# A change to a kernel

A Trainium2 kernel in Tile. Each change is traced through the code before it is run; then its result is given, and at the end why.

## The inputs

From the reference program:

~~~python
D_MODEL = 1024
BATCH = 1
SEQ = 256
DEPTH = 2
N_MIXERS = 2
SB_HEADS = 16
SB_HEAD_DIM = D_MODEL // SB_HEADS
Q_BLOCK = 128
D_RNN = (D_MODEL * 5) // 4
LRU_BLOCKS = 10
LRU_BLOCK_W = D_RNN // LRU_BLOCKS
CONV_W = 4
LRU_C = 8.0
D_FF = ((8 * D_MODEL // 3 + 127) // 128) * 128
N_SUB = 3
MACARON_W = 0.5
EPS = 1e-6
N_SB_LAYERS = (DEPTH + 1) // 2
N_LRU_LAYERS = DEPTH // 2
kernel_name = "hybrid_stickbreak_rglru_macaron_adaln"
_drawn_inputs = setup_inputs
def setup_inputs(seed: int = 0) -> dict:
    key = jax.random.key(seed)
    ks = jax.random.split(key, 24)
    D = D_MODEL
    f32 = jnp.float32
    nrm = lambda k, shape, s: jax.random.normal(k, shape, f32) * s
    x = nrm(ks[0], (BATCH, SEQ, D), 1.0)
    c = nrm(ks[1], (BATCH, D), 1.0)
    mod_w = nrm(ks[2], (DEPTH, D, N_SUB * 3 * D), 0.2 * D ** -0.5)
    mod_b = nrm(ks[3], (DEPTH, N_SUB * 3 * D), 0.05)
    norm_g = 1.0 + nrm(ks[4], (DEPTH, N_SUB, D), 0.02)
    ffn_w_gu = nrm(ks[5], (DEPTH, 2, D, 2 * D_FF), D ** -0.5)
    ffn_w_down = nrm(ks[6], (DEPTH, 2, D_FF, D), D_FF ** -0.5)
    sb_w_qkv = nrm(ks[7], (N_SB_LAYERS, D, 3 * D), D ** -0.5)
    sb_w_o = nrm(ks[8], (N_SB_LAYERS, D, D), D ** -0.5)
    lru_w_in = nrm(ks[9], (N_LRU_LAYERS, D, 2 * D_RNN), D ** -0.5)
    lru_conv_w = nrm(ks[10], (N_LRU_LAYERS, CONV_W, D_RNN), CONV_W ** -0.5)
    lru_conv_b = nrm(ks[11], (N_LRU_LAYERS, D_RNN), 0.02)
    lru_w_r = nrm(ks[12], (N_LRU_LAYERS, LRU_BLOCKS, LRU_BLOCK_W, LRU_BLOCK_W), LRU_BLOCK_W ** -0.5)
    lru_b_r = nrm(ks[13], (N_LRU_LAYERS, D_RNN), 0.1)
    lru_w_i = nrm(ks[14], (N_LRU_LAYERS, LRU_BLOCKS, LRU_BLOCK_W, LRU_BLOCK_W), LRU_BLOCK_W ** -0.5)
    lru_b_i = nrm(ks[15], (N_LRU_LAYERS, D_RNN), 0.1)
    a_c = jax.random.uniform(ks[16], (N_LRU_LAYERS, D_RNN), f32, 0.9, 0.999)
    a0 = a_c ** (1.0 / LRU_C)
    lru_lambda = jnp.log(a0) - jnp.log1p(-a0)
    lru_w_out = nrm(ks[17], (N_LRU_LAYERS, D_RNN, D), D_RNN ** -0.5)
    final_norm_g = 1.0 + nrm(ks[18], (D,), 0.02)
    return {"x": x, "c": c, "mod_w": mod_w, "mod_b": mod_b, "norm_g": norm_g,
            "ffn_w_gu": ffn_w_gu, "ffn_w_down": ffn_w_down,
            "sb_w_qkv": sb_w_qkv, "sb_w_o": sb_w_o,
            "lru_w_in": lru_w_in, "lru_conv_w": lru_conv_w, "lru_conv_b": lru_conv_b,
            "lru_w_r": lru_w_r, "lru_b_r": lru_b_r, "lru_w_i": lru_w_i, "lru_b_i": lru_b_i,
            "lru_lambda": lru_lambda, "lru_w_out": lru_w_out, "final_norm_g": final_norm_g}
def setup_inputs(seed=0):
    import zlib
    import numpy as np
    out = dict(_drawn_inputs(seed))
    spreads = {}
    factors = {'lru_b_r': 8.0, 'lru_b_i': 3.405, 'final_norm_g': 2.909}
    for name, (base, spread) in spreads.items():
        noise = np.random.default_rng([zlib.crc32(name.encode()), seed]).standard_normal(out[name].shape)
        drawn = base * np.exp(spread * noise) if base else spread * noise
        out[name] = __import__('jax').numpy.asarray(drawn.astype(out[name].dtype))
    for name, factor in factors.items():
        out[name] = (out[name] * factor).astype(out[name].dtype)
    return out
~~~

## The kernel

This version passes the check below. Parts that the changes do not touch are left out, as marked.

~~~python
from contextlib import ExitStack
import concourse.bass as bass
import concourse.tile as tile
from concourse import mybir
from concourse._compat import with_exitstack
F32 = mybir.dt.float32
F32R = mybir.dt.float32r
BF16 = mybir.dt.bfloat16
AF = mybir.ActivationFunctionType
ALU = mybir.AluOpType
# ... lines 11 to 17 stand in the diff
NF = DFF // P
DR = 1280
NR = DR // P
NB = NR // 2
S = 384
# ... lines 23 to 26 left out
CH = 2048
# ... lines 28 to 30 left out
OFF_MB = OFF_NG + 6 * KD
OFF_FG = OFF_MB + 2 * 9 * KD
OFF_CW = OFF_FG + KD
OFF_CB = OFF_CW + 4 * NR
OFF_BR = OFF_CB + NR
OFF_BI = OFF_BR + NR
OFF_LAM = OFF_BI + NR
NPAR = OFF_LAM + NR
# ... lines 39 to 47 left out
CELL = P
class Space:
    def __init__(self, name, cells, view, prev=()):
        self.name, self.cells, self.view, self.prev = name, cells, view, prev
        self.queue, self.head, self.live = [], 0, 0
# ... lines 53 to 55 left out
    def fit(self, n):
        best = None
        for a in range(self.cells - n + 1):
            part = self.free[a : a + n]
# ... lines 60 to 67 left out
class Buf:
    def __init__(self, space=None, n=1, ap=None, name=""):
        self.space, self.n, self.fixed, self.name = space, n, ap, name
        self.at, self.uses, self.hist, self.all = None, 0, {}, []
    def __call__(self):
        return self.fixed if self.fixed is not None else self.space.view(self.at, self.n)
# ... lines 74 to 78 left out
class Program:
# ... lines 80 to 82 left out
    def op(self, eng, cost, fn, r=(), w=(), after=(), table=None):
        o = Op()
        o.eng, o.cost, o.fn, o.table = eng, cost, fn, table
# ... lines 86 to 90 left out
        for acc, write in ((r, False), (w, True)):
# ... lines 92 to 132 left out
    def schedule(self):
# ... lines 134 to 149 left out
        table = None
        order = []
# ... lines 152 to 166 left out
        while len(order) < len(ops):
# ... lines 168 to 190 left out
            t, _, o = best
            cand[o.eng].remove(o)
            if o.table is not None and o.table != table:
                t = max(t, free["ACT"] + TABLE_NS)
                table = o.table
            o.start, o.end = t, t + o.cost
            free[o.eng] = o.end
            for b in o.allocs:
                sp = b.space
# ... lines 200 to 204 left out
            for b in o.bufs:
                b.uses -= 1
                if b.uses == 0 and b.space is not None:
                    sp = b.space
# ... lines 209 to 214 left out
                else:
                    b.rel = max(getattr(b, "rel", 0.0), o.end + 120.0)
            for s, data in o.succ:
                s.left -= 1
                s.ready = max(s.ready, o.end + self.lag(o, s, data))
                if not s.left:
                    cand[s.eng].append(s)
            order.append(o)
        return sorted(order, key=lambda o: o.start)
def c_act(n, psum=False, ptr=0):
    return (51.0 if psum else 93.0) + 0.8333 * n + 93.0 * ptr
# ... lines 226 to 232 stand in the diff
def trunk(ctx, tc, xT, cb, par, modw, gu0, gu, wdn, qk, wv, wo, win, wri, wout, out):
    nc = tc.nc
    act, dve, pe, pool, sp = nc.scalar, nc.vector, nc.tensor, nc.gpsimd, nc.sync
    ctx.enter_context(tc.manual_schedule())
    pr = Program()
    const = ctx.enter_context(tc.tile_pool(name="const", bufs=1))
    psum = ctx.enter_context(tc.tile_pool(name="ps", bufs=1, space=PSUM))
    def f32(ap):
        return ap.bitcast(F32)
    def ring(name, n, cols, dt=F32, pl=const):
        tiles = [pl.tile([P, cols], dt, tag=f"{name}{i}", name=f"{name}{i}") for i in range(n)]
        return Space(name, n, lambda at, _: tiles[at]), tiles
    banks, _ = ring("bank", 8, 512, pl=psum)
    banks.exclusive = True
    rawr, _ = ring("raw", 3, CH)
# ... lines 248 to 261 stand in the diff
    def new_phase(r_cells, f_cells):
        k = len(phases)
        prev = phases[-1]["spaces"] if phases else ()
        ph = {"size": (r_cells, f_cells)}
        def view(which):
            def v(at, n):
                enter(k)
                return phase["tiles"][which][:, at * CELL : (at + n) * CELL]
            return v
        ph["spaces"] = tuple(
            Space(f"ph{k}{n}", c, view(i), prev) for i, (n, c) in enumerate((("r", r_cells), ("f", f_cells))))
        phases.append(ph)
        return ph["spaces"]
    def enter(k):
# ... lines 276 to 281 left out
        pl = st.enter_context(tc.tile_pool(name=f"ph{k}", bufs=1, reuse_waits="tile"))
        tiles = []
        for n, c, dt in zip("rf", phases[k]["size"], (F32R, F32)):
            tiles.append(pl.tile([P, c * CELL], dt, name=f"arena{n}{k}") if c else None)
        phase.update(tiles=tiles, stack=st, now=k)
    def fixed(name, cols, dt=F32):
        return const.tile([P, cols], dt, tag=name, name=name)
    x = [Buf(ap=fixed(f"x{d}", T)) for d in range(KD)]
    cact = Buf(ap=fixed("cact", D))
    pars = Buf(ap=fixed("pars", NPAR))
    eps_t = fixed("eps", 1)
# ... lines 293 to 303 stand in the diff
        pool.memset(t[:, 0:4], 0.0)
    tri = fixed("tri", P, F32R)
# ... lines 306 to 312 stand in the diff
    psp = Buf(ap=fixed("psp", NR))
    def col(off, n=1):
        return pars()[:, off : off + n]
    def dma(dst, src, n, w):
        return pr.op("DMA", c_dma(n), lambda: sp.dma_start(dst(), src), w=w)
    def A(o, i, f, n, r, w, table=None, psum=False, ptr=0, after=(), **kw):
        def fn():
            act.activation(o(), i(), f, **{k: (v() if callable(v) else v) for k, v in kw.items()})
        return pr.op("ACT", c_act(n, psum, ptr), fn, r, w, after, table)
    def V(fn, n, r, w, cost=None):
        return pr.op("DVE", cost or c_dve(n), fn, r, w)
    def load(src, n, name):
        raw = Buf(rawr, name=f"raw_{name}")
        dma(lambda: raw()[:, :n], src, n, [raw])
        res = []
        for a in range(0, n, HALF):
            m = min(n - a, HALF)
            h, lo = Buf(whr, name=f"wh_{name}"), Buf(wlr, name=f"wl_{name}")
            def fh(h=h, a=a, m=m):
                act.activation(h()[:, :m], raw()[:, a : a + m], AF.Copy)
            def fl(h=h, lo=lo, a=a, m=m):
                dve.tensor_tensor(lo()[:, :m], raw()[:, a : a + m], f32(h()[:, :m]), ALU.subtract)
            pr.op("ACT", c_act(m), fh, [raw], [h])
            V(fl, m, [raw, h], [lo])
            res.append((h, lo))
        return res
    class Acc:
        def __init__(self, name):
            self.b = Buf(banks, name=name)
            self.started = False
        def group(self, part, o, w, wc, xs, xc, stop, parts=(None,), passes=(0, 1, 2)):
            b = self.b
            start = not self.started
            self.started = True
            wh, wl = w
            xh, xl = xs
            def fn():
                seq = ((wh, xh), (wh, xl), (wl, xh))
                for n, i in enumerate(passes):
                    u, v = seq[i]
                    pe.matmul(o(b()), wc(u()), xc(v()), start=start and n == 0, stop=stop and n == len(passes) - 1,
                              skip_group_check=True)
            n = xs_n[0]
            rd = [wh, wl] + [(t, q) for t in (xh, xl) for q in parts]
            if not start:
                rd.append((b, "start"))
            wr = [(b, part)] + ([(b, "start")] if start else [])
            return pr.op("PE", c_mm(n, len(passes)), fn, rd, wr)
    xs_n = [T]
# ... lines 362 to 370 stand in the diff
        if key not in mraw:
            mraw[key] = Buf(ap=fixed(f"mr{l}{s}{w}", KD))
            mfin[key] = Buf(ap=fixed(f"mf{l}{s}{w}", KD))
        m = mraw[key]
# ... lines 375 to 382 stand in the diff
        rr = [(m, t) for t in range(t0, t0 + n)]
        ww = [(f, t) for t in range(t0, t0 + n)]
        mi = lambda: m()[:, t0 : t0 + n]
        fo = lambda: f()[:, t0 : t0 + n]
        if w == 0:
            V(lambda: dve.tensor_tensor(fo(), mi(), col(b, n), ALU.add), n, rr + [pars], ww)
            return
        V(lambda: dve.tensor_tensor(mi(), mi(), col(b, n), ALU.add), n, rr + [pars], rr)
        if w == 1:
            g = OFF_NG + (l * 3 + s) * KD + t0
            V(lambda: dve.scalar_tensor_tensor(fo(), mi(), 1.0, col(g, n), ALU.add, ALU.mult), n, rr + [pars], ww)
        else:
            wt = MAC if s != 1 else 1.0
            V(lambda: dve.tensor_scalar(fo(), mi(), 1.0, wt, ALU.add, ALU.mult), n, rr, ww)
    def mods(l, s, ws):
        for w in ws:
# ... lines 399 to 512 stand in the diff
        V(lambda: dve.tensor_tensor(y[1](), a(), f32(y[0]()), ALU.subtract), n, [a, y[0]], [y[1]])
    def ffn(l, s, nxt, hook):
# ... lines 515 to 559 stand in the diff
        V(lambda: dve.tensor_scalar(nlam(), col(OFF_LAM, NR), -1.0, 0.0, ALU.mult, ALU.max), NR, [pars], [nlam])
# ... lines 561 to 567 stand in the diff
        def v_mm(fp, tb):
# ... lines 569 to 575 stand in the diff
                acc.started = True
# ... lines 577 to 585 stand in the diff
            b = acc.b
            y = Buf(R, 4, name=f"vh{fp}"), Buf(R, 4, name=f"vl{fp}")
            rd = [(b, 0), (b, 1)]
            A(y[0], b, AF.Copy, 512, rd, [y[0]], psum=True)
# ... lines 590 to 684 stand in the diff
        def tail(c):
            hook(8 + c)
            if c == 0:
                values(6)
                sums(7)
# ... lines 690 to 706 stand in the diff
            for tap in range(1, 4):
                V(lambda tap=tap: dve.scalar_tensor_tensor(c(), xb()[:, 1 + tap : 1 + tap + T],
                                                           col(OFF_CW + tap * NR + n), c(), ALU.mult, ALU.add), T,
                  [xb, pars, c], [c])
            y = Buf(R, 2, name=f"ch{n}"), Buf(R, 2, name=f"cl{n}")
            split(y, c, T)
            return y
        def gates(n, y):
            acc = Acc(f"ri{n}")
# ... lines 716 to 719 left out
            for g in range(2):
                c0 = (n % 4) * 256 + g * P
                group(acc, (g, 0), lambda b, g=g: b[:, g * T : (g + 1) * T], w[0],
                      lambda u, c0=c0: u[:, c0 : c0 + P], y, lambda v: v, T, True)
            b = acc.b
            r = rr[n] = Buf(F, 2, name=f"r{n}")
            i = Buf(sgr)
            sig.append(A(r, lambda: b()[:, :T], AF.Sigmoid, T, [(b, (0, 0)), pars], [r], table="sig", psum=True, ptr=1,
                         bias=lambda: col(OFF_BR + n)))
            sig.append(A(i, lambda: b()[:, T:], AF.Sigmoid, T, [(b, (1, 0)), pars], [i], table="sig", psum=True, ptr=1,
                         bias=lambda: col(OFF_BI + n)))
            t = th[n] = Buf(F, 2, name=f"th{n}")
# ... lines 732 to 762 stand in the diff
        for n in range(NR):
            r, t = rr[n], th[n]
            exps.append(A(r, r, AF.Exp, T, [r, nsp], [r], table="exp", ptr=1, scale=lambda n=n: nsp()[:, n : n + 1],
                          after=sig))
            q = Buf(ar)
            A(q, r, AF.Square, T, [r], [q])
            V(lambda q=q, t=t: dve.scalar_tensor_tensor(t(), q(), 1.0, t(), ALU.add, ALU.mult), T, [q, t], [t])
        for n in range(NR):
            r, t, c = rr[n], th[n], xc[n]
            sqs.append(A(t, t, AF.Sqrt, T, [t], [t], table="sqrt", after=exps))
            V(lambda c=c, t=t: dve.tensor_tensor(c(), c(), t(), ALU.mult), T, [c, t], [c])
            V(lambda c=c, t=t, r=r: dve.tensor_tensor_scan(t(), r(), c(), 0.0, ALU.mult, ALU.add), T, [c, r], [t])
        for n in range(NR):
            g, t = gt[n], th[n]
            A(g, g, AF.Gelu_apprx_tanh, T, [g], [g], table="gelu", after=sqs)
            a = Buf(ar)
            V(lambda a=a, g=g, t=t: dve.tensor_tensor(a(), t(), g(), ALU.mult), T, [t, g], [a])
            y = Buf(R, 2, name=f"yh{n}"), Buf(R, 2, name=f"yl{n}")
# ... lines 781 to 806 stand in the diff
        1: [(i, (0, 2, 1), i) for i in range(KD)] + [(i + 4, (0, 2, 0), i) for i in range(KD)],
        2: [(i, (0, 2, 2), i) for i in range(KD)] + [(4 + 2 * i, (1, 0, 1), i) for i in range(KD)]
        + [(6 + 2 * i, (1, 0, 0), i) for i in range(KD)] + [(8 + 2 * i, (1, 0, 2), i) for i in range(KD)]
# ... lines 810 to 814 left out
    def hook(ph):
        left = sorted(plan[ph], key=lambda e: e[0])
        def fn(pos):
            while left and left[0][0] <= pos:
                _, key, t = left.pop(0)
                mod_tile(*key, t)
                if t == KD - 1:
                    mod_final(*key)
        return fn
    ffn(0, 0, (0, 1), hook(0))
    attention(0, 1, (0, 2), hook(1))
    ffn(0, 2, (1, 0), hook(2))
# ... lines 827 to 832 stand in the diff
    load_after, now, last = {}, None, None
    for o in acts:
        if o.table is None:
            continue
        if o.table != now:
            load_after.setdefault(last, []).append(o.table)
            now = o.table
# ... lines 840 to 847 left out
def _layout(i):
    import numpy as np
    def cols(v):
# ... lines 851 to 859 left out
    gu = i["ffn_w_gu"].reshape(4, KD, P, 2, NF, P)
# ... lines 861 to 874 left out
def kernel(**inputs):
# ... lines 876 to 881 left out
    for name in _INS:
        a = laid[name]
        arrays[f"in_{name}"] = a
        args.append(nc.dram_tensor(f"in_{name}", a.shape, mybir.dt.from_np(a.dtype), kind="ExternalInput").ap())
    args.append(nc.dram_tensor("out_0", (P, KD, T), F32, kind="ExternalOutput").ap())
# ... lines 887 to 891 left out
~~~

## The check

Each version is built for the chip and then run in the instruction-level simulator with its race detector on. The run must end, and the outputs must be finite and agree with the reference within bounds. A version can fail by a data race, a semaphore race, a deadlock, NaN or inf, wrong values, a read of memory that it has not written, or a refusal by the build. The simulator fills memory that was never written with NaN and refuses most reads of bytes that still belong to an earlier tile. Tile gives a tile its slot at its first write; tiles of one tag take their slots in the order in which the code first writes them, while other ready work may be reordered; a deadlock over slots is found when the kernel is built.

## Change 1, to the kernel above

~~~diff
--- before.py
+++ after.py
@@ -11,7 +11,7 @@
 PSUM = bass.MemoryType.PSUM
 P = 128
 T = 256
-TH = 128
+TX = T + 2
 D = 1024
 KD = D // P
 DFF = 2816
@@ -226,7 +226,7 @@
 def c_dve(n):
     return 68.0 + 1.042 * n
 def c_mm(n, passes=3):
-    return passes * (n / 2.4 + 2.6)
+    return passes * (max(n, 256) / 2.4 + 2.5)
 def c_dma(n):
     return n * P * 4 / 360.0 + 20.0
 @with_exitstack
@@ -248,14 +248,15 @@
     modr, _ = ring("rawm", 3, D)
     whr, _ = ring("wh", 7, HALF, F32R)
     wlr, _ = ring("wl", 7, HALF, F32R)
-    hxr, _ = ring("hx", 16, T, F32R)
-    sqr, _ = ring("sq", 4, TH)
-    ssqr, _ = ring("ssq", 3, TH)
-    rmsr, _ = ring("rms", 2, TH)
-    rstr, _ = ring("rst", 3, TH)
-    hpr, _ = ring("hpre", 4, TH)
+    hxr, _ = ring("hx", 20, TX, F32R)
+    sqr, _ = ring("sq", 2, T)
+    ssqr, _ = ring("ssq", 2, T)
+    rmsr, _ = ring("rms", 1, T)
+    rstr, _ = ring("rst", 1, T)
+    hpr, _ = ring("hpre", 3, T)
+    bcr, _ = ring("bc", 2, 2)
     sgr, _ = ring("sg", 3, T)
-    ar, _ = ring("a", 3, T)
+    ar, at = ring("a", 3, T)
     xbr, xbt = ring("xb", 2, T + 4)
     phase = {"tiles": None, "stack": None, "now": -1}
     phases = []
@@ -293,11 +294,11 @@
     pool.memset(eps_t, EPS)
     ones = fixed("ones", P)
     pool.memset(ones, 1.0)
-    tri32 = fixed("tri32", P)
+    tri32 = at[0][:, :P]
     pool.affine_select(tri32, ones, [[-1, P]], ALU.is_ge, 0.0, base=0, channel_multiplier=1)
-    mask = fixed("mask", S)
+    mask = fixed("mask", 2 * S)
     pool.memset(mask, 0.0)
-    for o in (0, 256):
+    for o in (0, T, 2 * T, 2 * T + P):
         pool.affine_select(mask[:, o : o + P], mask[:, o : o + P], [[1, P]], ALU.is_gt, NEG,
                            base=0, channel_multiplier=-1)
     for t in xbt:
@@ -306,7 +307,6 @@
     dve.tensor_copy(tri, tri32)
     one_r = fixed("one_r", P, F32R)
     dve.tensor_copy(one_r, ones)
-    junk = fixed("junk", D, BF16)
     lam = Buf(ap=fixed("lam", NR))
     nlam = Buf(ap=fixed("nlam", NR))
     nsp = Buf(ap=fixed("nsp", NR))
@@ -362,9 +362,6 @@
     def group(acc, part, o, w, wc, xs, xc, n, stop, parts=(None,)):
         xs_n[0] = n
         return acc.group(part, o, w, wc, xs, xc, stop, parts)
-    ALLC = slice(None)
-    def hs(h):
-        return slice(h * TH, (h + 1) * TH)
     mraw, mfin = {}, {}
     def mod_tile(l, s, w, t):
         key = (l, s, w)
@@ -375,8 +372,8 @@
         raw = Buf(modr)
         dma(raw, modw[l, (s * 3 + w) * KD + t], D, [raw])
         def fn():
-            dve.scalar_tensor_tensor(junk, raw(), 1.0, cact(), ALU.mult, ALU.mult, accum_out=m()[:, t : t + 1])
-        V(fn, D, [raw, cact], [(m, t)])
+            dve.scalar_tensor_tensor(raw(), raw(), 1.0, cact(), ALU.mult, ALU.mult, accum_out=m()[:, t : t + 1])
+        V(fn, D, [raw, cact], [raw, (m, t)])
     def mod_final(l, s, w, t0=0, n=KD):
         m, f = mraw[l, s, w], mfin[l, s, w]
         b = OFF_MB + (l * 9 + s * 3 + w) * KD + t0
@@ -399,114 +396,114 @@
             for t in range(KD):
                 mod_tile(l, s, w, t)
             mod_final(l, s, w)
-    ssq, hcur = {}, {}
-    def add_square(gen, d, h):
-        xi = lambda: x[d]()[:, hs(h)]
+    ssq, hcur, gcur = {}, {}, {}
+    def add_square(gen, d):
         if d == 0:
-            q = ssq[gen, h] = Buf(ssqr)
-            A(q, xi, AF.Square, TH, [(x[d], h)], [q])
+            q = ssq[gen] = Buf(ssqr)
+            A(q, x[d], AF.Square, T, [x[d]], [q])
             return
         q = Buf(sqr)
-        A(q, xi, AF.Square, TH, [(x[d], h)], [q])
+        A(q, x[d], AF.Square, T, [x[d]], [q])
         if d < KD - 1:
-            a = ssq[gen, h]
-            V(lambda: dve.tensor_tensor(a(), a(), q(), ALU.add), TH, [q, a], [a])
+            a = ssq[gen]
+            V(lambda: dve.tensor_tensor(a(), a(), q(), ALU.add), T, [q, a], [a])
         else:
-            ssq[gen, h] = (ssq[gen, h], q)
-    def rstd(gen, h):
-        a, q = ssq.pop((gen, h))
+            ssq[gen] = (ssq[gen], q)
+    def rstd(gen):
+        a, q = ssq.pop(gen)
         b = Buf(banks)
-        pr.op("PE", c_mm(TH, 4), lambda: pe.matmul(b()[:, :TH], ones, a(), start=True, stop=False), [a], [b])
-        pr.op("PE", c_mm(TH, 4), lambda: pe.matmul(b()[:, :TH], ones, q(), start=False, stop=True), [q, b], [b])
+        pr.op("PE", c_mm(T, 4), lambda: pe.matmul(b()[:, :T], ones, a(), start=True, stop=False), [a], [b])
+        pr.op("PE", c_mm(T, 4), lambda: pe.matmul(b()[:, :T], ones, q(), start=False, stop=True), [q, b], [b])
         r = Buf(rmsr)
-        A(r, lambda: b()[:, :TH], AF.Sqrt, TH, [b], [r], table="sqrt", psum=True, ptr=1, bias=eps_t, scale=1.0 / D)
+        A(r, lambda: b()[:, :T], AF.Sqrt, T, [b], [r], table="sqrt", psum=True, ptr=1, bias=eps_t, scale=1.0 / D)
         o = Buf(rstr)
-        V(lambda: dve.reciprocal(o(), r()), TH, [r], [o], cost=70 + 6.27 * TH)
+        V(lambda: dve.reciprocal(o(), r()), T, [r], [o], cost=70 + 6.27 * T)
         return o
-    def h_tiles(gen):
-        hcur[gen] = [(Buf(hxr), Buf(hxr)) for _ in range(KD)]
-        return hcur[gen]
-    def norm_chunk(gen, d, h, q):
-        l, s = gen
-        hp = Buf(hpr)
-        gs, sh = mfin[l, s, 1], mfin[l, s, 0]
-        hh, hl = hcur[gen][d]
+    def scaled(gen, d):
+        gs, sh = mfin[gen + (1,)], mfin[gen + (0,)]
+        hi, lo = Buf(hxr), Buf(hxr)
+        gcur.setdefault(gen, []).append((hi, lo))
         c = slice(d, d + 1)
-        V(lambda: dve.scalar_tensor_tensor(hp(), x[d]()[:, hs(h)], gs()[:, c], q(), ALU.mult, ALU.mult), TH,
-          [(x[d], h), (gs, d), q], [hp])
-        A(lambda: hh()[:, hs(h)], hp, AF.Identity, TH, [hp, (sh, d)], [(hh, h)], ptr=1, bias=lambda: sh()[:, c])
-        V(lambda: dve.scalar_tensor_tensor(hl()[:, hs(h)], hp(), sh()[:, c], f32(hh()[:, hs(h)]), ALU.add,
-                                           ALU.subtract), TH, [hp, (sh, d), (hh, h)], [(hl, h)])
-    def norm_half(gen, h):
-        q = rstd(gen, h)
-        if gen not in hcur:
-            h_tiles(gen)
+        shc = lambda: sh()[:, c].to_broadcast([P, 2])
+        A(lambda: hi()[:, T:], shc, AF.Copy, 2, [(sh, d)], [(hi, 1)])
+        V(lambda: dve.tensor_tensor(lo()[:, T:], shc(), f32(hi()[:, T:]), ALU.subtract), 2, [(sh, d), (hi, 1)], [(lo, 1)])
+        A(lambda: hi()[:, :T], x[d], AF.Copy, T, [x[d], (gs, d)], [(hi, 0)], ptr=1, scale=lambda: gs()[:, c])
+        V(lambda: dve.scalar_tensor_tensor(lo()[:, :T], x[d](), gs()[:, c], f32(hi()[:, :T]), ALU.mult, ALU.subtract), T,
+          [x[d], (gs, d), (hi, 0)], [(lo, 0)])
+    def norm_chunk(gen, d, q):
+        gs, sh = mfin[gen + (1,)], mfin[gen + (0,)]
+        hp, hi, lo = Buf(hpr), Buf(hxr), Buf(hxr)
+        hcur.setdefault(gen, []).append((hi, lo))
+        c = slice(d, d + 1)
+        V(lambda: dve.scalar_tensor_tensor(hp(), x[d](), gs()[:, c], q(), ALU.mult, ALU.mult), T, [x[d], (gs, d), q], [hp])
+        A(lambda: hi()[:, :T], hp, AF.Identity, T, [hp, (sh, d)], [hi], ptr=1, bias=lambda: sh()[:, c])
+        V(lambda: dve.scalar_tensor_tensor(lo()[:, :T], hp(), sh()[:, c], f32(hi()[:, :T]), ALU.add, ALU.subtract), T,
+          [hp, (sh, d), hi], [lo])
+    def norm(gen, q):
         for d in range(KD):
-            norm_chunk(gen, d, h, q)
+            norm_chunk(gen, d, q)
     def down(l, s, nxt, srcs, ys, nlast, hook=None):
-        accs = [Acc(f"acc_{l}_{s}_{i}") for i in range(4)]
+        accs = [Acc(f"acc_{l}_{s}_{i}") for i in range(5)]
+        place = [(accs[d // 2], d % 2) for d in range(7)] + [(accs[4], 0)]
         gate = mfin[l, s, 2]
         n = len(srcs)
         ws = []
-        def residual(d, h, b, part, cols):
-            c = ALLC if h is None else hs(h)
-            xs = [(x[d], q) for q in ((0, 1) if h is None else (h,))]
+        def step(d, k):
+            acc, j = place[d]
+            group(acc, j, lambda b: b[:, j * T : (j + 1) * T], ws[k], lambda u: u[:, d * P : (d + 1) * P], ys(k),
+                  lambda v: v[:, :T], T, k == 2 * n - 1)
+        def residual(d):
+            acc, j = place[d]
             def fn():
-                o = x[d]()[:, c]
-                dve.scalar_tensor_tensor(o, b()[:, cols], gate()[:, d : d + 1], o, ALU.mult, ALU.add)
-            V(fn, cols.stop - cols.start, [(b, part), (gate, d)] + xs, xs)
+                dve.scalar_tensor_tensor(x[d](), acc.b()[:, j * T : (j + 1) * T], gate()[:, d : d + 1], x[d](), ALU.mult,
+                                         ALU.add)
+            V(fn, T, [(acc.b, j), (gate, d), x[d]], [x[d]])
+            add_square(nxt, d)
+            if nxt != "end":
+                scaled(nxt, d)
         for c in range(n):
             ws += load(srcs[c], CH, f"dn_{l}_{s}_{c}")
             if hook is not None:
                 hook(c)
-            if c >= n - nlast:
-                continue
-            for d in range(KD):
-                i, j = divmod(d, 2)
-                for k in (2 * c, 2 * c + 1):
-                    group(accs[i], (j, 0), lambda b, j=j: b[:, j * T : (j + 1) * T], ws[k],
-                          lambda u, d=d: u[:, d * P : (d + 1) * P], ys(k), lambda v: v, T, k == 2 * (n - nlast) - 1)
-                if j == 1 and c == n - nlast - 1:
-                    for d2 in (d - 1, d):
-                        residual(d2, None, accs[i].b, (d2 % 2, 0), slice((d2 % 2) * T, (d2 % 2 + 1) * T))
-        for h in range(2):
-            for i in range(KD // 2):
-                acc = Acc(f"acc2_{l}_{s}_{h}_{i}")
-                b = acc.b
-                for j in range(2):
-                    d = 2 * i + j
-                    for k in range(2 * (n - nlast), 2 * n):
-                        group(acc, (j, 0), lambda b, j=j: b[:, j * TH : (j + 1) * TH], ws[k],
-                              lambda u, d=d: u[:, d * P : (d + 1) * P], ys(k), lambda v, h=h: v[:, hs(h)], TH,
-                              k == 2 * n - 1)
-                for j in range(2):
-                    residual(2 * i + j, h, b, (j, 0), slice(j * TH, (j + 1) * TH))
-                    add_square(nxt, 2 * i + j, h)
-            if nxt == "end":
-                final_half(h)
-            else:
-                norm_half(nxt, h)
-    def up(accs, regions, ws, hx_, halves):
-        if halves:
-            order = [(i, h) for h in range(2) for i in range(len(accs))]
-        else:
-            order = [(i, None) for i in range(len(accs))]
-        for i, h in order:
-            for k in range(KD):
-                for g in range(regions):
-                    c0 = (k % 4) * 256 + g * P
-                    n = T if h is None else TH
-                    a = g * T + (h or 0) * TH
-                    group(accs[i], (g, h or 0) if halves else (g, 0), lambda b, a=a, n=n: b[:, a : a + n], ws[i][k // 4],
-                          lambda u, c0=c0: u[:, c0 : c0 + P], hx_[k],
-                          (lambda v: v) if h is None else (lambda v, h=h: v[:, hs(h)]), n, k == KD - 1,
-                          parts=(0, 1) if h is None else (h,))
-    def swiglu_tile(acc, y, halves):
+            if c < n - nlast:
+                for d in range(KD):
+                    for k in (2 * c, 2 * c + 1):
+                        step(d, k)
+        for ds in ((0, 1), (2, 3), (4, 5), (6,), (7,)):
+            for d in ds:
+                for k in range(2 * (n - nlast), 2 * n):
+                    step(d, k)
+            for d in ds:
+                residual(d)
+    def up(acc, ws, hx_):
+        for k in range(KD):
+            for g in range(2):
+                c0 = (k % 4) * 256 + g * P
+                group(acc, (g, 0), lambda b, g=g: b[:, g * T : (g + 1) * T], ws[k // 4],
+                      lambda u, c0=c0: u[:, c0 : c0 + P], hx_[k], lambda v: v[:, :T], T, k == KD - 1)
+    def up_first(gen, ws):
+        accs = [Acc(f"first_{gen}_{g}") for g in range(2)]
+        gx = gcur.pop(gen)
+        for k in range(KD):
+            for g in range(2):
+                c0 = (k % 4) * 256 + g * P
+                group(accs[g], 0, lambda b: b[:, :TX], ws[k // 4], lambda u, c0=c0: u[:, c0 : c0 + P], gx[k],
+                      lambda v: v, TX, k == KD - 1, parts=(0, 1))
+        q = rstd(gen)
+        col2 = Buf(bcr)
+        def evict(g):
+            b, t = accs[g].b, Buf(hpr)
+            V(lambda: dve.tensor_copy(col2()[:, g : g + 1], b()[:, T : T + 1]), 1, [b], [(col2, g)])
+            V(lambda: dve.tensor_tensor(t(), b()[:, :T], q(), ALU.mult), T, [b, q], [t])
+            return t, (col2, g), lambda: col2()[:, g : g + 1]
+        ts = [evict(g) for g in range(2)]
+        norm(gen, q)
+        return ts
+    def swiglu_tile(acc, y):
         b = acc.b
         sg, a = Buf(sgr), Buf(ar)
-        pa = lambda g: [(b, (g, h)) for h in range(2 if halves else 1)]
-        A(sg, lambda: b()[:, :T], AF.Silu, T, pa(0), [sg], table="silu", psum=True)
-        V(lambda: dve.tensor_tensor(a(), b()[:, T:], sg(), ALU.mult), T, pa(1) + [sg], [a])
+        A(sg, lambda: b()[:, :T], AF.Silu, T, [(b, (0, 0))], [sg], table="silu", psum=True)
+        V(lambda: dve.tensor_tensor(a(), b()[:, T:], sg(), ALU.mult), T, [(b, (1, 0)), sg], [a])
         split(y, a, T)
     def split(y, a, n):
         A(y[0], a, AF.Copy, n, [a], [y[0]])
@@ -515,45 +512,42 @@
         j = 2 * l + (s == 2)
         R, F = new_phase(2 * NF * 2, 0)
         ys = []
-        f0 = 0
+        def tile_out():
+            ys.append((Buf(R, 2), Buf(R, 2)))
+            return ys[-1]
         if j == 0:
             f0 = SQ
             accs = [Acc(f"g0_{f}") for f in range(SQ)]
-            q = [rstd((0, 0), h) for h in range(2)]
-            hx_ = h_tiles((0, 0))
+            q = rstd((0, 0))
             for k in range(KD):
                 for w in (1, 0):
                     mod_tile(0, 0, w, k)
                     mod_final(0, 0, w, k, 1)
-                for h in range(2):
-                    norm_chunk((0, 0), k, h, q[h])
+                norm_chunk((0, 0), k, q)
                 ws = load(gu0[k], CH, f"gu0_{k}")
                 for f in range(SQ):
                     for g in range(2):
                         c0 = ((f % 4) * 2 + g) * P
                         group(accs[f], (g, 0), lambda b, g=g: b[:, g * T : (g + 1) * T], ws[f // 4],
-                              lambda u, c0=c0: u[:, c0 : c0 + P], hx_[k], lambda v: v, T, k == KD - 1, parts=(0, 1))
+                              lambda u, c0=c0: u[:, c0 : c0 + P], hcur[0, 0][k], lambda v: v[:, :T], T, k == KD - 1)
             for f in range(SQ):
-                y = Buf(R, 2, name=f"ah{f}"), Buf(R, 2, name=f"al{f}")
-                swiglu_tile(accs[f], y, False)
-                ys.append(y)
-        hx_ = hcur[l, s]
-        f = f0
-        while f < NF:
+                swiglu_tile(accs[f], tile_out())
+        else:
+            f0 = 1
+            (g, gr, gc), (u, ur, uc) = up_first((l, s), load(gu[j, 0], CH, f"gu_{j}_0"))
+            sg, a = Buf(sgr), Buf(ar)
+            A(sg, g, AF.Silu, T, [g, gr], [sg], table="silu", ptr=1, bias=gc)
+            V(lambda: dve.scalar_tensor_tensor(a(), u(), uc(), sg(), ALU.add, ALU.mult), T, [u, ur, sg], [a])
+            split(tile_out(), a, T)
+        for f in range(f0, NF):
             hook(f)
-            m = 2 if f == 0 else 1
-            accs = [Acc(f"g_{j}_{f + i}") for i in range(m)]
-            ws = [load(gu[j, f + i], CH, f"gu_{j}_{f + i}") for i in range(m)]
-            up(accs, 2, ws, hx_, m == 2)
-            for i in range(m):
-                y = Buf(R, 2, name=f"ah{f}"), Buf(R, 2, name=f"al{f}")
-                swiglu_tile(accs[i], y, m == 2)
-                ys.append(y)
-            f += m
+            acc = Acc(f"g_{j}_{f}")
+            up(acc, load(gu[j, f], CH, f"gu_{j}_{f}"), hcur[l, s])
+            swiglu_tile(acc, tile_out())
         down(l, s, nxt, [wdn[j, :, 2 * c : 2 * c + 2, :].rearrange("p k d -> p (k d)") for c in range(NF // 2)],
              lambda k: ys[k], 2, lambda c: hook(NF + 2 * c))
     def attention(l, s, nxt, hook):
-        R, F = new_phase(96, 30)
+        R, F = new_phase(88, 30)
         A(lam, lambda: col(OFF_LAM, NR), AF.Abs, NR, [pars], [lam])
         A(lam, lam, AF.Exp, NR, [lam], [lam], table="lnexp", scale=-1.0)
         A(lam, lam, AF.Ln, NR, [lam], [lam], table="lnexp", bias=1.0)
@@ -561,7 +555,6 @@
         V(lambda: dve.tensor_tensor(lam(), lam(), nlam(), ALU.add), NR, [lam, nlam], [lam])
         V(lambda: dve.tensor_scalar(nsp(), lam(), -LRU_C, None, ALU.mult), NR, [lam], [nsp])
         V(lambda: dve.tensor_scalar(psp(), lam(), LRU_C, None, ALU.mult), NR, [lam], [psp])
-        hx_ = hcur[l, s]
         vs, qs, zs, ws_, os_ = {}, {}, {}, {}, {}
         def v_load(fp):
             vs[fp] = (Acc(f"v{fp}"), load(wv[fp], CH, f"v{fp}"))
@@ -569,7 +562,7 @@
             acc, w = vs[fp]
             for k in range(KD):
                 c0 = (k % 4) * 256
-                hh, hl = hx_[k]
+                hh, hl = hcur[l, s][k]
                 wh, wl = w[k // 4]
                 b = acc.b
                 start = not acc.started
@@ -577,9 +570,9 @@
                 def fn(start=start, k=k, hh=hh, hl=hl, wh=wh, wl=wl, c0=c0, b=b):
                     o = b()[:, tb * T : (tb + 1) * T]
                     for n, (u, v) in enumerate(((hh, wh), (hh, wl), (hl, wh))):
-                        pe.matmul(o, u()[:, hs(tb)], v()[:, c0 : c0 + 256], start=start and n == 0,
+                        pe.matmul(o, u()[:, tb * P : (tb + 1) * P], v()[:, c0 : c0 + 256], start=start and n == 0,
                                   stop=k == KD - 1 and n == 2, skip_group_check=True)
-                pr.op("PE", c_mm(T), fn, [wh, wl, (hh, tb), (hl, tb)] + ([] if start else [(b, "start")]),
+                pr.op("PE", c_mm(T), fn, [wh, wl, hh, hl] + ([] if start else [(b, "start")]),
                       [(b, tb)] + ([(b, "start")] if start else []))
         def v_out(fp):
             acc, _ = vs[fp]
@@ -590,95 +583,100 @@
             V(lambda: dve.tensor_tensor(y[1](), b(), f32(y[0]()), ALU.subtract), 512, rd + [y[0]], [y[1]])
             vs[fp] = y
         def q_proj(f):
+            w = load(qk[f], CH, f"qk{f}")
+            y = qs[f] = Buf(R, 4, name=f"qh{f}"), Buf(R, 4, name=f"ql{f}")
+            if f == 0:
+                def put(g, t, rd, c):
+                    cols = slice(g * T, (g + 1) * T)
+                    A(lambda: y[0]()[:, cols], t, AF.Identity, T, [t, rd], [(y[0], g)], ptr=1, bias=c)
+                    V(lambda: dve.scalar_tensor_tensor(y[1]()[:, cols], t(), c(), f32(y[0]()[:, cols]), ALU.add,
+                                                       ALU.subtract), T, [t, rd, (y[0], g)], [(y[1], g)])
+                for g, v in enumerate(up_first((l, s), w)):
+                    put(g, *v)
+                return
             acc = Acc(f"qk{f}")
-            w = load(qk[f], CH, f"qk{f}")
-            up([acc], 2, [w], hx_, False)
+            up(acc, w, hcur[l, s])
             b = acc.b
-            y = Buf(R, 4, name=f"qh{f}"), Buf(R, 4, name=f"ql{f}")
             rd = [(b, (0, 0)), (b, (1, 0))]
             A(y[0], b, AF.Copy, 512, rd, [y[0]], psum=True)
             V(lambda: dve.tensor_tensor(y[1](), b(), f32(y[0]()), ALU.subtract), 512, rd + [y[0]], [y[1]])
-            qs[f] = y
+        W2 = 2 * S
+        B0, B1 = slice(0, 2 * T), slice(2 * T, W2)
+        def two(ap, o, step, n):
+            return ap[:, o : o + 2 * step].rearrange("p (e t) -> p e t", e=2)[:, :, step - n :]
         def scores(f):
             qh, ql = qs.pop(f)
             z = zs[f] = Buf(F, 6, name=f"z{f}")
-            for e in range(2):
+            for blk, cols in enumerate((B0, B1)):
                 b = Buf(banks)
-                rows = slice(e * 64, (e + 1) * 64)
-                def fn(b=b, rows=rows):
-                    for o, kc, qc in ((slice(0, T), slice(T, T + P), slice(0, T)),
-                                      (slice(T, S), slice(T + P, 2 * T), slice(P, T))):
-                        for n, (u, v) in enumerate(((qh, qh), (qh, ql), (ql, qh))):
-                            pe.matmul(b()[:, o], u()[rows, kc], v()[rows, qc], start=n == 0 and o.start == 0,
-                                      stop=n == 2, skip_group_check=True)
-                pr.op("PE", c_mm(T) + c_mm(P), fn, [qh, ql], [b])
-                V(lambda b=b, e=e: dve.scalar_tensor_tensor(z()[:, e * S : (e + 1) * S], b()[:, :S], 0.125, mask,
-                                                            ALU.mult, ALU.add), S, [b], [(z, e)])
+                n = cols.stop - cols.start
+                def fn(b=b, blk=blk):
+                    w = T - blk * P
+                    for e in range(2):
+                        rows = slice(e * 64, (e + 1) * 64)
+                        kc, qc = slice(T + blk * P, T + (blk + 1) * P), slice(blk * P, T)
+                        for i, (u, v) in enumerate(((qh, qh), (qh, ql), (ql, qh))):
+                            pe.matmul(b()[:, e * w : (e + 1) * w], u()[rows, kc], v()[rows, qc],
+                                      start=i == 0 and e == 0, stop=i == 2, skip_group_check=True)
+                pr.op("PE", 2 * c_mm(T), fn, [qh, ql], [b])
+                V(lambda b=b, cols=cols, n=n: dve.scalar_tensor_tensor(z()[:, cols], b()[:, :n], 0.125, mask[:, cols],
+                                                                       ALU.mult, ALU.add), n, [b], [(z, blk)])
             u = Buf(F, 6, name=f"u{f}")
-            A(u, z, AF.Abs, 2 * S, [z], [u])
-            A(u, u, AF.Exp, 2 * S, [u], [u], table="lnexp", scale=-1.0)
-            A(u, u, AF.Ln, 2 * S, [u], [u], table="lnexp", bias=1.0)
-            V(lambda: dve.scalar_tensor_tensor(u(), z(), 0.0, u(), ALU.max, ALU.add), 2 * S, [z, u], [u])
+            A(u, z, AF.Abs, W2, [z], [u])
+            A(u, u, AF.Exp, W2, [u], [u], table="lnexp", scale=-1.0)
+            A(u, u, AF.Ln, W2, [u], [u], table="lnexp", bias=1.0)
+            V(lambda: dve.scalar_tensor_tensor(u(), z(), 0.0, u(), ALU.max, ALU.add), W2, [z, u], [u])
             y = ws_[f] = Buf(R, 6, name=f"sh{f}"), Buf(R, 6, name=f"sl{f}")
-            split(y, u, 2 * S)
+            split(y, u, W2)
         def sums(f):
-            sh, sl = ws_.pop(f)
+            sp_ = ws_.pop(f)
             z = zs.pop(f)
-            for e in range(2):
+            for blk, cols in enumerate((B0, B1)):
                 b = Buf(banks)
-                def fn(b=b, e=e):
-                    def mm(o, w, q, c, start=False, stop=True):
-                        pe.matmul(b()[:, o], w, q()[:, e * S + c.start : e * S + c.stop], start=start, stop=stop,
-                                  skip_group_check=True)
-                    mm(slice(0, T), tri, sh, slice(0, T), True, False)
-                    mm(slice(0, T), tri, sl, slice(0, T))
-                    for q in (sh, sl):
-                        mm(slice(T, S), tri, q, slice(T, S))
-                    for q in (sh, sl):
-                        mm(slice(P, T), one_r, q, slice(T, S))
-                pr.op("PE", c_mm(T, 2) + c_mm(P, 4), fn, [sh, sl], [b])
-                V(lambda b=b, e=e: dve.tensor_tensor(z()[:, e * S : (e + 1) * S], z()[:, e * S : (e + 1) * S], b()[:, :S],
-                                                     ALU.subtract), S, [b, (z, e)], [(z, e)])
-            A(z, z, AF.Exp, 2 * S, [z], [z], table="lnexp")
+                n = cols.stop - cols.start
+                def fn(b=b, blk=blk, cols=cols, n=n):
+                    for i, q in enumerate(sp_):
+                        pe.matmul(b()[:, :n], tri, q()[:, cols], start=i == 0, stop=i == 1, skip_group_check=True)
+                    if blk == 0:
+                        for q in sp_:
+                            pe.matmul(two(b(), 0, T, P), one_r, q()[:, B1], start=False, stop=True, skip_group_check=True)
+                pr.op("PE", c_mm(512, 2) + c_mm(T, 2) if blk == 0 else c_mm(T, 2), fn, list(sp_), [b])
+                V(lambda b=b, cols=cols, n=n: dve.tensor_tensor(z()[:, cols], z()[:, cols], b()[:, :n], ALU.subtract), n,
+                  [b, (z, blk)], [(z, blk)])
+            A(z, z, AF.Exp, W2, [z], [z], table="lnexp")
             y = os_[f] = Buf(R, 6, name=f"wh{f}"), Buf(R, 6, name=f"wl{f}")
-            split(y, z, 2 * S)
+            split(y, z, W2)
         def values(f):
             wh, wl = os_.pop(f)
             vh, vl = vs[f // 2]
             b = Buf(banks)
-            for e in range(2):
-                def fn(e=e):
-                    for o, tb, c in ((slice(e * T, (e + 1) * T), 0, slice(0, T)),
-                                     (slice(e * T + P, (e + 1) * T), 1, slice(T, S))):
-                        vc = slice(tb * T + (f % 2) * P, tb * T + (f % 2 + 1) * P)
-                        for n, (u, v) in enumerate(((vh, wh), (vh, wl), (vl, wh))):
-                            pe.matmul(b()[:, o], u()[:, vc], v()[:, e * S + c.start : e * S + c.stop],
-                                      start=e == 0 and tb == 0 and n == 0, stop=n == 2, skip_group_check=True)
-                pr.op("PE", c_mm(T) + c_mm(P), fn, [vh, vl, wh, wl] + ([(b, 0)] if e else []), [(b, e)])
+            def fn():
+                for tb, cols in enumerate((B0, B1)):
+                    vc = slice(tb * T + (f % 2) * P, tb * T + (f % 2 + 1) * P)
+                    o = b() if tb == 0 else two(b(), 0, T, P)
+                    for i, (u, v) in enumerate(((vh, wh), (vh, wl), (vl, wh))):
+                        pe.matmul(o, u()[:, vc], v()[:, cols], start=tb == 0 and i == 0, stop=i == 2,
+                                  skip_group_check=True)
+            pr.op("PE", c_mm(512) + c_mm(T), fn, [vh, vl, wh, wl], [b])
             oh, ol = os_[f] = Buf(R, 2, name=f"oh{f}"), Buf(R, 2, name=f"ol{f}")
             for e in range(2):
                 rows = slice(e * 64, (e + 1) * 64)
                 bi = lambda e=e, rows=rows: b()[rows, e * T : (e + 1) * T]
-                A(lambda rows=rows: oh()[rows, :], bi, AF.Copy, T, [(b, e)], [(oh, e)], psum=True)
+                A(lambda rows=rows: oh()[rows, :], bi, AF.Copy, T, [b], [(oh, e)], psum=True)
                 V(lambda rows=rows, bi=bi: dve.tensor_tensor(ol()[rows, :], bi(), f32(oh()[rows, :]), ALU.subtract), T,
-                  [(b, e), (oh, e)], [(ol, e)])
-        for fp in (0, 1):
+                  [b, (oh, e)], [(ol, e)])
+        def v_proj(fp):
             v_load(fp)
-        for tb in range(2):
-            for fp in (0, 1):
+            for tb in range(2):
                 v_mm(fp, tb)
-        for fp in (0, 1):
             v_out(fp)
         for f in range(8):
             hook(f)
             q_proj(f)
             if f >= 2:
                 values(f - 2)
-            if f in (2, 4):
-                v_load(f // 2 + 1)
-                for tb in range(2):
-                    v_mm(f // 2 + 1, tb)
-                v_out(f // 2 + 1)
+            if f in (0, 1, 3, 5):
+                v_proj((f + 1) // 2)
             if f >= 1:
                 sums(f - 1)
             scores(f)
@@ -690,17 +688,14 @@
             if c == 2:
                 values(7)
         down(l, s, nxt, [wo[:, 2 * c : 2 * c + 2, :].rearrange("p k d -> p (k d)") for c in range(4)],
-             lambda k: os_[k], 1, tail)
+             lambda k: os_[k], 2, tail)
     def rglru(l, s, nxt):
-        R, F = new_phase(2 * 16, 2 * 44)
-        hx_ = hcur[l, s]
+        R, F = new_phase(2 * 16, 2 * 43)
         xc, rr, th, gt, sig, wg = {}, {}, {}, {}, [], {}
-        def conv(acc, n, halves):
-            b = acc.b
+        def conv(n, evict):
             e = n % 2
-            pa = [(b, (e, h)) for h in range(2 if halves else 1)]
             xb = Buf(xbr)
-            A(lambda: xb()[:, 4:], lambda: b()[:, e * T : (e + 1) * T], AF.Copy, T, pa, [xb], psum=True)
+            evict(e, xb)
             c = xc[n] = Buf(F, 2, name=f"xc{n}")
             V(lambda: dve.tensor_scalar(c(), xb()[:, 1 : 1 + T], col(OFF_CW + n), col(OFF_CB + n), ALU.mult, ALU.add), T,
               [xb, pars], [c])
@@ -732,31 +727,35 @@
             sig.append(A(t, r, AF.Tanh, T, [r, psp], [t], table="sig", ptr=1, scale=lambda: psp()[:, n : n + 1]))
             c = xc[n]
             V(lambda: dve.tensor_tensor(c(), c(), i(), ALU.mult), T, [c, i], [c])
-        pend = []
-        n2 = 0
-        while n2 < NB:
-            m = 2 if n2 == 0 else 1
-            accs = [Acc(f"xb{n2 + i}") for i in range(m)]
-            ws = [load(win[1, n2 + i], CH, f"xb{n2 + i}") for i in range(m)]
-            up(accs, 2, ws, hx_, m == 2)
-            for n, y in pend:
-                gates(n, y)
-            pend = []
-            for i in range(m):
-                for e in range(2):
-                    n = 2 * (n2 + i) + e
-                    pend.append((n, conv(accs[i], n, m == 2)))
-            n2 += m
+        def xb_proj(n2):
+            w = load(win[1, n2], CH, f"xb{n2}")
+            if n2 == 0:
+                ts = up_first((l, s), w)
+                def evict(e, xb):
+                    t, rd, c = ts[e]
+                    A(lambda: xb()[:, 4:], t, AF.Identity, T, [t, rd], [xb], ptr=1, bias=c)
+            else:
+                acc = Acc(f"xb{n2}")
+                up(acc, w, hcur[l, s])
+                def evict(e, xb):
+                    A(lambda: xb()[:, 4:], lambda: acc.b()[:, e * T : (e + 1) * T], AF.Copy, T, [(acc.b, (e, 0))], [xb],
+                      psum=True)
+            return [(2 * n2 + e, conv(2 * n2 + e, evict)) for e in range(2)]
         def gate_proj(n2):
             acc = Acc(f"gt{n2}")
-            up([acc], 2, [load(win[0, n2], CH, f"gt{n2}")], hx_, False)
+            up(acc, load(win[0, n2], CH, f"gt{n2}"), hcur[l, s])
             b = acc.b
             for e in range(2):
                 g = gt[2 * n2 + e] = Buf(F, 2, name=f"gt{2 * n2 + e}")
                 A(g, lambda e=e: b()[:, e * T : (e + 1) * T], AF.Copy, T, [(b, (e, 0))], [g], psum=True)
-        gate_proj(0)
-        for n, y in pend:
-            gates(n, y)
+        pend = []
+        for n2 in range(NB + 1):
+            nxt_pend = xb_proj(n2) if n2 < NB else []
+            if n2 == NB:
+                gate_proj(0)
+            for n, y in pend:
+                gates(n, y)
+            pend = nxt_pend
         for n2 in range(1, NB):
             gate_proj(n2)
         exps, sqs, ys = [], [], []
@@ -781,26 +780,25 @@
             split(y, a, T)
             ys.append(y)
         down(l, s, nxt, [wout[:, 2 * c : 2 * c + 2, :].rearrange("p k d -> p (k d)") for c in range(NB)],
-             lambda k: ys[k], 1)
-    def final_half(h):
-        q = rstd("end", h)
-        for d0 in (0, 4):
+             lambda k: ys[k], 2)
+    def final():
+        q = rstd("end")
+        def put(d0):
             o = Buf(rawr)
-            for d in range(d0, d0 + 4):
-                V(lambda d=d, d0=d0, o=o: dve.scalar_tensor_tensor(
-                    o()[:, (d - d0) * TH : (d - d0 + 1) * TH], x[d]()[:, hs(h)], col(OFF_FG + d), q(), ALU.mult, ALU.mult),
-                  TH, [(x[d], h), pars, q], [(o, d)])
-            pr.op("DMA", c_dma(4 * TH),
-                  lambda d0=d0, o=o: sp.dma_start(out[:, d0 : d0 + 4, hs(h)], o()[:, : 4 * TH].rearrange("p (d t) -> p d t", d=4)),
-                  [o], [])
+            for d in (d0, d0 + 1):
+                V(lambda d=d: dve.scalar_tensor_tensor(o()[:, (d - d0) * T : (d - d0 + 1) * T], x[d](), col(OFF_FG + d), q(),
+                                                   ALU.mult, ALU.mult), T, [x[d], pars, q], [(o, d)])
+            pr.op("DMA", c_dma(2 * T),
+                  lambda: sp.dma_start(out[:, d0 : d0 + 2, :], o()[:, : 2 * T].rearrange("p (d t) -> p d t", d=2)), [o], [])
+        for d0 in range(0, KD, 2):
+            put(d0)
     dma(cact, cb, D, [cact])
     A(cact, cact, AF.Silu, D, [cact], [cact], table="silu")
     for d in range(KD):
-        dma(x[d], xT[:, d, :], T, [(x[d], 0), (x[d], 1)])
+        dma(x[d], xT[:, d, :], T, [x[d]])
     dma(pars, par, NPAR, [pars])
-    for h in range(2):
-        for d in range(KD):
-            add_square((0, 0), d, h)
+    for d in range(KD):
+        add_square((0, 0), d)
     plan = {
         0: [(SQ + i, (0, 0, 2), i) for i in range(KD)] + [(SQ + 1 + i, (0, 1, 1), i) for i in range(KD)]
         + [(SQ + 2 + i, (0, 1, 0), i) for i in range(KD)] + [(SQ + 8 + 2 * i, (0, 1, 2), i) for i in range(KD)],
@@ -827,6 +825,7 @@
     ffn(1, 0, (1, 1), hook(3))
     rglru(1, 1, (1, 2))
     ffn(1, 2, "end", lambda f: None)
+    final()
     order = pr.schedule()
     trunk.estimate = max(o.end for o in order)
     acts = [o for o in order if o.eng == "ACT"]
~~~

### Trace

1. Hunks in order.
- `TH` becomes `TX = T + 2` = 258; `c_mm` is a cost only.
- Rings: `hx` 20 × TX F32R; `sq`, `ssq`, `rms`, `rst`, `hpre` at width T; new `bc`; `at` exposed.
- `tri32` aliases `at[0][:, :P]`; `mask` has 768 columns, diagonals at 0, 256, 512, 640.
- `junk` removed; `mod_tile` writes in place on `raw`.
- Full-width norm; new `scaled`, `up_first`; `down` uses five banks, `place`.
- `ffn`, `q_proj`, `xb_proj`: first tile through `up_first`.
- Attention arena R 96→88 cells; `scores`, `sums`, `values` regrouped into B0 (512 columns) and B1 (256); `v_proj` at f = 0, 1, 3, 5; `nlast` 2.
- `rglru` F arena 88→86 cells; `final` stores two d per DMA.

2. `scores`, operands. For one `blk` there is one bank, `b = Buf(banks)`. Inside one `fn` the loop runs `rows = slice(e * 64, (e + 1) * 64)` with `u()[rows, kc]`, `v()[rows, qc]`.
- blk 0: w = 256. e=0 issues three matmuls, K=64, operands from partition 0, output `b()[:, 0:256]`. e=1 issues three from partition 64, output `b()[:, 256:512]`.
- blk 1: w = 128. Outputs are 0:128 and 128:256, `kc` = 384:512, `qc` = 128:256.
- M = 128 in every case, so each matmul writes all four quadrants.

3. Do the two heads collide in PSUM? The Trainium skill, "TensorE: Matmul & The Clock Gate", states that the row tile follows the operands' start partition and that matmuls in distinct row groups run concurrently, starting a few ns apart. Program order of start and end therefore does not stop e=0's third matmul overlapping e=1's first. The Trainium skill, "PSUM — Partial Sum Buffer", states that two TensorE writes from different row tiles of one tiling mode into one bank × quadrant raise the collision error, and that software must separate them. Both heads now write one PSUM tile, back to back on one engine. Two TensorE instructions get queue order only. The removed loop `for e in range(2): b = Buf(banks)` gave each head its own bank, and that separation goes with it. `banks.exclusive` acts on scheduled ops, and both heads sit inside one op. This is a bank conflict at `scores(0)`, blk 0, on every schedule.

4. Accumulate flags in `scores`. `start=i == 0 and e == 0` clears the bank's bits once. Head 1's first matmul finds clear bits on its columns and overwrites, then adds. The arithmetic is sound apart from step 3.

5. Mask. B0 holds head 0 at 0:256 and head 1 at 256:512, with key block 0 against queries 0..255, so the diagonals lie at 0 and 256. B1 holds the heads at 512:640 and 640:768, both diagonal. This matches `(0, T, 2 * T, 2 * T + P)`, and 640 + 128 = 768 stays in bounds.

6. `two(b(), 0, T, P)` takes columns 0:512 as [2, 256] and keeps `128:`, giving 128:256 and 384:512: the later queries of each head. The moving operand `q()[:, B1]` has 256 columns ordered head 0, head 1, which lines up. In `sums` the `tri` matmul with `start=i == 0` has set the bits on 0:512, so the `one_r` matmuls add. In `values` tb 0 writes 512 fp32 columns, exactly one bank, and tb 1 adds onto set bits. All of these have K=128, a single row tile. The evictions read rows e·64 and columns e·T, as written.

7. `tri32 = at[0][:, :P]`. `affine_select` writes it and `dve.tensor_copy(tri, tri32)` reads it at setup. The later ring users of `a` (first in `swiglu_tile`) write from the same VectorE queue, on the same tile object whose write-after-read Tile tracks. Nothing reads `tri32` after the copy.

8. `scaled` and `up_first`.
- Columns 0:256 hold x·gs; columns 256:258 hold the shift, both split hi/lo. All 258 columns are written before `lambda v: v` reads them.
- The matmul gives Wᵀ(x·gs) and Wᵀ·sh. `evict` multiplies by rstd per token and `col2` carries column T, which reproduces Wᵀ(x·gs·rstd + sh).
- 258 fp32 values are 1032 bytes, inside a bank, with an even count.
- `AF.Copy` with a pointer `scale` and a `to_broadcast` input is new; the Trainium skill does not say that either is refused.
- `norm_chunk` writes only `[:, :T]`, and its readers use `v[:, :T]` or `tb * P` slices, so the stale tail is not read.

9. Are the mods declared before `scaled` looks them up? In layer 0's first `ffn`, SQ is left out. The (0,1,·) entries run up to SQ + 22, and `hook(NF + 2 * c)` reaches 22 + 20 = 42. Phase 1's last position is 11, reached by `hook(8 + 3)` before the residual loop. The plans for phases 2 and 3 are partly left out.

10. Ring counts.
- `hx`: during `down` the old `hcur` is dead and `gcur` takes 16 of 20 slots. `norm` needs `q` and takes 16 more as `gcur` pairs free up after their matmuls, which do not depend on `norm`.
- `hpre`: two `t` tiles plus one `hp` make 3. In `ffn`, `t` is freed by Silu and the following op, which are independent of `hp`.
- `wh`: `nlast` = 2 keeps four pairs live out of 7.
- Banks: five accumulators leave three for `values`, `sums` and `rstd`.
- `ssq`: one live per generation. No cycle appears here.

11. Arena R = 88 cells. After f = 5, four V pairs hold 32 cells, and the O pairs grow to 32 as the V pairs free. A q pair takes 8, and the s and w pairs take 12 each. At f = 6: V2 and V3 16, five O pairs 20, q 8, w 12 to 24, s 12, at most 80. The fit logic is left out. rglru F: four sets of ten 2-cell tiles make 80 cells of 86. `values(f - 2)` needs `vs[(f-2)//2]`: V0 comes at f=0, V1 at f=1, V2 at f=3, V3 at f=5, each before its use.

12. SBUF change per partition.
- Growth: `hx` +4736 B, `ssq` +512, `hpre` +1024, `mask` +1536.
- Savings: `rst` −512, `junk` −2048, `tri32` −512.
- Net is about +4.3 KiB. The attention arena shrinks 4 KiB and the rglru arena 1 KiB. `HALF` is left out, so the total cannot be formed.

13. `down` and `final`. `place` gives d = 0..5 in pairs, d=6 on `accs[3]` and d=7 on `accs[4]`. Each `Acc` starts once, so a second region overwrites on clear bits. Residuals follow both members' last matmuls. `final` writes 512 columns of a raw slot and stores exactly those. In `mod_tile`, output and input coincide exactly, and `raw` is listed as written.

14. Weighing. Indices, flags and first writes close. A refusal by the build over space or the new Copy forms is possible but not shown by the printed lines. The fault that the lines do show is step 3: two row tiles write one PSUM bank with nothing between them, first at `scores(0)`. The forecast is a PSUM bank conflict reported as a race.

Verdict before the run: it fails with a data race (chance of passing: 14 in 100).

### Result

The version failed with a data race.

~~~text
PsumBankConflict: PSUM bank conflict (core 0): PE WRITE(bank0_63) and the earlier PE WRITE(bank0_63) both use PSUM bank 0, partitions 0-31, and nothing orders them: the earlier instruction is PE instruction #1645 and engine PE is only synchronized with PE instructions through #1636. PSUM collision: two Tensor Engine matmuls from different row tiles (stationary operands at SBUF partitions 0 and 64, tiling mode 64x128) write the same PSUM bank quadrant (partitions 0-127 and 0-127) without ordering. The PE array runs different row tiles of one tiling mode concurrently; on trn2 this is NRT error 1004 (PSUM_COLLISION) at 4 or more fp32 columns per matmul and silently wrong sums at 1-2 columns.
Prior Instruction I-2407 :  PE Matmult wait:S[DVE_49]>=269 out=[dt.float32@bank0_63_set:[[512, 128], [1, 256]]] in=[dt.float32r@arenar1_2385_set:[[11264, 64], [1, 256]], dt.float32r@arenar1_2385_set+768:[[11264, 64], [1, 128]]] start_tensor_calc=False stop_tensor_calc=True tile_size=(64, 128) tile_position=(0, 0) 
Current Instruction I-2408 :  PE Matmult out=[dt.float32@bank0_63_set+256:[[512, 128], [1, 256]]] in=[dt.float32r@arenar1_2385_set+720896:[[11264, 64], [1, 256]], dt.float32r@arenar1_2385_set+721152:[[11264, 64], [1, 128]]] start_tensor_calc=False stop_tensor_calc=False tile_size=(64, 128) tile_position=(64, 0) 
~~~

## Trying a fix

Step 3 found this fault: instructions I-2407 and I-2408 are `scores`' head 0 at row position 0 and head 1 at 64, both writing bank 0, unordered. A repair must separate the row tiles; a bank per head does so while `z` keeps the B0/B1 layout.

~~~diff
--- before.py
+++ after.py
@@ -608,18 +608,21 @@
             qh, ql = qs.pop(f)
             z = zs[f] = Buf(F, 6, name=f"z{f}")
-            for blk, cols in enumerate((B0, B1)):
+            for e in range(2):
                 b = Buf(banks)
-                n = cols.stop - cols.start
-                def fn(b=b, blk=blk):
-                    w = T - blk * P
-                    for e in range(2):
-                        rows = slice(e * 64, (e + 1) * 64)
+                rows = slice(e * 64, (e + 1) * 64)
+                def fn(b=b, rows=rows):
+                    for blk in range(2):
+                        o = slice(blk * T, T + blk * P)
                         kc, qc = slice(T + blk * P, T + (blk + 1) * P), slice(blk * P, T)
                         for i, (u, v) in enumerate(((qh, qh), (qh, ql), (ql, qh))):
-                            pe.matmul(b()[:, e * w : (e + 1) * w], u()[rows, kc], v()[rows, qc],
-                                      start=i == 0 and e == 0, stop=i == 2, skip_group_check=True)
+                            pe.matmul(b()[:, o], u()[rows, kc], v()[rows, qc],
+                                      start=i == 0 and blk == 0, stop=i == 2, skip_group_check=True)
                 pr.op("PE", 2 * c_mm(T), fn, [qh, ql], [b])
-                V(lambda b=b, cols=cols, n=n: dve.scalar_tensor_tensor(z()[:, cols], b()[:, :n], 0.125, mask[:, cols],
-                                                                       ALU.mult, ALU.add), n, [b], [(z, blk)])
+                for blk, blkc in enumerate((B0, B1)):
+                    n = T - blk * P
+                    o = slice(blk * T, T + blk * P)
+                    cols = slice(blkc.start + e * n, blkc.start + (e + 1) * n)
+                    V(lambda b=b, cols=cols, o=o: dve.scalar_tensor_tensor(z()[:, cols], b()[:, o], 0.125, mask[:, cols],
+                                                                           ALU.mult, ALU.add), n, [b], [(z, blk)])
             u = Buf(F, 6, name=f"u{f}")
             A(u, z, AF.Abs, W2, [z], [u])
~~~

Each bank now takes matmuls of one row tile only: columns 0:256 for the first key block, then 256:384 for the second, with one `start`. The four evictions cover all 768 columns of `z`, so mask, `sums` and `values` keep their layout. `scores` still takes two banks. The schedule shifts slightly, and code after `scores(0)`, such as the stepped outputs through `two` and the rest of `rglru`, may hide a second fault; that seems less likely than a pass. Chance of passing: 84 in 100.

The patched version passed the check.

The run confirms that a bank per head cures the conflict: no bank now holds unordered writes of two row tiles. It writes no explicit wait. It gives up the score banks shared by both heads, so `z` is filled by four evictions instead of two, while `mask`, `sums` and `values` keep the change's grouping. The printed code shows no second place with K = 64 (patched version not run on a chip).

## Why change 1 failed

The rule that decides the case comes from the message and from the Trainium skill, "PSUM — Partial Sum Buffer": two TensorE writes from different row tiles of one tiling mode must not meet unordered in one bank quadrant, whatever their columns. The original `scores` used the same row slices and was protected by `b = Buf(banks)` inside its head loop.

A chip would meet this fault too: that page reports error 1004 for this pairing at 4 or more fp32 columns, and these matmuls write 256 or 128 (this version on a chip: not run).

The trace in hindsight. Step 3 decided it, with the place and the lost protection; step 2 gives the operands and columns that it needed. Three side statements are false, and none bears on the fault. Step 7 has the later users of ring `a` writing from VectorE, but in `rglru` `A(q, r, AF.Square, T, [r], [q])` with `q = Buf(ar)` writes that ring from ScalarE. Step 11 has four V pairs hold 32 cells after f = 5, but in the printed order `values(1)` and `values(3)`, the last readers of V0 and V1, come before `v_proj(3)`, so only V2 and V3, 16 cells, are then live. The figures of step 12 net 7808 − 3072 = 4736 B, about 4.6 KiB, not 4.3, and they omit the small ring `bc`. Steps 9, 11 and 12 rested on left-out lines (`SQ`, the plans, the fit logic, `HALF`), and so did step 3's reading of `banks.exclusive`.

The message comes from the run, so the build had accepted the forms and the space that steps 8, 12 and 14 doubted. The patched version's pass shows no second fault in the simulator; it settles nothing about those forms on a chip.

To carry over. When a change regroups matmuls with K below 128 into shared PSUM tiles, list for each bank the start partitions of the operands that write it. Two different row tiles of one tiling mode that would write one bank quadrant need separate banks, separate quadrants, or a wait or an explicit drain between them, even at disjoint columns.
